# A change to a kernel

A Trainium2 kernel in Tile. Each change is traced through the code before it is run; then its result is given, and at the end why.

## The inputs

From the reference program:

~~~python
D_MODEL = 2048
BATCH = 1
SEQ = 256
DEPTH = 1
DEC_BATCH = 8
DEC_SEQ = 8
PAST_LEN = 2048
PAGE_SIZE = 128
MIX_WIDTH = D_MODEL
LRU_WIDTH = MIX_WIDTH // 2
LRU_BLOCKS = 8
LRU_BLOCK = LRU_WIDTH // LRU_BLOCKS
CONV_WIDTH = 4
LRU_C = 8.0
RWKV_WIDTH = MIX_WIDTH - LRU_WIDTH
RWKV_HEAD = 64
RWKV_HEADS = RWKV_WIDTH // RWKV_HEAD
DECAY_LORA = 64
A_LORA = 64
G_LORA = 160
SHIFT_WIDTH = 3 * RWKV_WIDTH + DECAY_LORA + A_LORA + G_LORA
P_TOTAL = 2 * LRU_WIDTH + SHIFT_WIDTH
RWKV_SPLITS = [RWKV_WIDTH, 2 * RWKV_WIDTH, 3 * RWKV_WIDTH,
               3 * RWKV_WIDTH + DECAY_LORA, 3 * RWKV_WIDTH + DECAY_LORA + A_LORA]
DECAY_SCALE = math.exp(-0.5)
N_MEM = 256
X_HEADS = 4
X_HEAD_DIM = D_MODEL // X_HEADS
D_FF = 4 * D_MODEL
LN_EPS = 1e-5
GN_EPS = 64e-5
ALPHA = (2 * DEPTH) ** 0.25
BETA = (8 * DEPTH) ** -0.25
kernel_name = "hymba_rglru_rwkv7_memxattn_step"
~~~

The reference program's inputs, by name, type and shape:

~~~text
x_prompt: float32 [1, 256, 2048]
x_sample: float32 [8, 8, 2048]
mem_prompt: float32 [1, 256, 2048]
cache_mem_k: float32 [1, 8, 256, 4, 512]
cache_mem_v: float32 [1, 8, 256, 4, 512]
state_lru_h: float32 [1, 8, 1024]
state_lru_conv: float32 [1, 8, 3, 1024]
state_rwkv_S: float32 [1, 8, 16, 64, 64]
state_rwkv_shift: float32 [1, 8, 3360]
w_in: float32 [1, 2048, 5408]
lru_conv_w: float32 [1, 4, 1024]
lru_conv_b: float32 [1, 1024]
lru_wa: float32 [1, 8, 128, 128]
lru_ba: float32 [1, 1024]
lru_wx: float32 [1, 8, 128, 128]
lru_bx: float32 [1, 1024]
lru_L: float32 [1, 1024]
rwkv_mu: float32 [1, 3360]
rwkv_w0: float32 [1, 1024]
rwkv_w_up: float32 [1, 64, 1024]
rwkv_a0: float32 [1, 1024]
rwkv_a_up: float32 [1, 64, 1024]
rwkv_g_up: float32 [1, 160, 1024]
rwkv_k_k: float32 [1, 1024]
rwkv_k_a: float32 [1, 1024]
rwkv_r_k: float32 [1, 16, 64]
rwkv_ln_w: float32 [1, 1024]
rwkv_ln_b: float32 [1, 1024]
w_out: float32 [1, 2048, 2048]
ln1_g: float32 [1, 2048]
ln1_b: float32 [1, 2048]
xa_wq: float32 [1, 2048, 2048]
xa_wk: float32 [1, 2048, 2048]
xa_wv: float32 [1, 2048, 2048]
xa_wo: float32 [1, 2048, 2048]
ln2_g: float32 [1, 2048]
ln2_b: float32 [1, 2048]
mlp_w1: float32 [1, 2048, 8192]
mlp_w2: float32 [1, 8192, 2048]
ln3_g: float32 [1, 2048]
ln3_b: float32 [1, 2048]
~~~

## The kernel

This version passes the check below. Parts that the changes do not touch are left out, as marked.

~~~python
import math
from contextlib import ExitStack
import numpy as np
import concourse.bass as bass
import concourse.tile as tile
from concourse import mybir
F32 = mybir.dt.float32
F32R = mybir.dt.float32r
AF = mybir.ActivationFunctionType
ALU = mybir.AluOpType
AX = mybir.AxisListType
PSUM = bass.MemoryType.PSUM
DRAM = bass.MemoryType.DRAM
D = 2048
NTOK = 320
NP = 256
KT = 16
HD = 64
NPAIR = 8
ALPHA = 2.0 ** 0.25
DECAY = math.exp(-0.5)
LN_EPS = 1e-5
GN_EPS = 64e-5
XSCALE = 512 ** -0.5
LRU_C = 8.0
T_CODE = [24, 25, 26]
WIN_TILES = []
# ... lines 28 to 30 left out
def _groups(n, first):
    g, m = [], 0
    while m < n:
        s = first if m == 0 else 1
        g.append((m, s))
        m += s
    return g
G_IN = _groups(len(WIN_TILES), 4)
G_SQ = _groups(16, 4)
G_V = [(0, 4), (4, 4), (8, 4), (12, 4)]
G_WO = [(0, 4), (4, 2)] + [(m, 1) for m in range(6, 16)]
C_ID, C_BO, C_ONE, C_ML, C_MU = 0, 128, 256, 384, 384 + 320
C_BM = C_MU + 256
C_MB = C_BM + 8
C_N = C_MB + 64
def _const_block():
# ... lines 47 to 53 left out
    same = (t[:, None] // 8 == t[None, :] // 8).astype(np.float32)
# ... lines 55 to 57 left out
    c[:, C_ML:C_ML + 320] = np.tile(ml.reshape(64, 320), (2, 1))
    c[:, C_MU:C_MU + 256] = np.tile(mu.reshape(64, 256), (2, 1))
    c[:, C_BM:C_BM + 8] = (p[:, None] % 64 // 8 == np.arange(8)[None, :])
    off = (t[:, None] // 32 == t[None, :] // 32) & (t[:, None] // 16 > t[None, :] // 16)
    c[:, C_MB:C_MB + 64] = np.tile(off, (2, 1))
    return c
VEC = {}
_n = 0
# ... lines 66 to 71 left out
NVEC = _n
DER = {}
# ... lines 74 to 78 left out
NDER = _n
NTMP = 18
NPB = 3
MARGIN = 0.3
KSTEP = 0.0
class Sched:
    def __init__(self):
        self.clock = 0.0
        self.free = {"V": 0.0, "A": 0.0, "G": 0.0}
        self.tasks = []
        self.cur = None
    def account(self, e, op, a, k):
        out = a[0] if a else k["out"]
        n = 1
        for d in out.shape[1:]:
            n *= d
        if e == "T":
            m = a[1].shape[-1]
            if a[1].dtype == F32R:
                c = max(n / 2400.0, 0.107)
            else:
                c = max(m / 128 * 0.214, 4 * n / 2400.0)
                c *= 0.3 if m <= 32 else 0.75 if m <= 64 else 1.0
            self.clock += c
            if self.cur is not None:
                self.cur.t = max(self.cur.t, self.clock + 0.2)
            return
        if e == "V":
            c = 0.06 + 5.5e-3 * n if op == "reciprocal" else 0.12 + 1.06e-3 * n
        elif e == "A":
            c = 0.22 + 0.75e-3 * n
        else:
            c = 0.15 + 2.1e-3 * n
        t = self.clock if self.cur is None else max(self.clock, self.cur.t)
        end = max(self.free[e], t) + c
        self.free[e] = end
        if self.cur is not None:
            self.cur.t = end + 0.1
    def dma(self, t=2.5):
        if self.cur is not None:
            self.cur.t = max(self.clock, self.cur.t) + t
    def add(self, gen, name=None, after=0.0):
        self.tasks.append(Task(gen, name, self.clock + after))
    def alive(self, name):
        return any(t.name == name for t in self.tasks)
    def step(self, task):
        prev, self.cur = self.cur, task
        task.t = max(task.t, self.clock)
        try:
            x = next(task.gen)
            task.pe = x == PE
            if x and x != PE:
                task.t = max(task.t, self.clock) + x
        except StopIteration:
            self.tasks.remove(task)
        self.cur = prev
    def tick(self, budget=2.0):
        c0 = self.clock
        moved = True
        while moved:
            moved = False
            for task in list(self.tasks):
                if task not in self.tasks:
                    continue
                if task.pe:
                    ok = task.t + MARGIN <= self.clock and self.clock - c0 <= budget
                else:
                    ok = task.t <= self.clock + 0.1
                if ok:
                    self.step(task)
                    moved = True
    def drain(self, upto=None):
        while self.tasks and (upto is None or self.alive(upto)):
            t = min(self.tasks, key=lambda t: t.t)
            if t.pe:
                self.clock = max(self.clock, t.t)
            self.step(t)
class Task:
    def __init__(self, gen, name, t):
        self.gen, self.name, self.t, self.pe = gen, name, t, True
PE = "PE"
class Eng:
    def __init__(self, eng, e, sch):
        self._x = (eng, e, sch)
    def __getattr__(self, op):
        eng, e, sch = self._x
        f = getattr(eng, op)
        def call(*a, **k):
            r = f(*a, **k)
            sch.account(e, op, a, k)
            return r
        return call
class Stream:
    def __init__(self, nc, sch, A, V, G, raw, hp, lp, srcs, ahead_load, ahead_conv):
        self.nc, self.sch, self.A, self.V, self.G = nc, sch, A, V, G
        self.raw, self.hp, self.lp = raw, hp, lp
        self.srcs = srcs
        self.al, self.ac = ahead_load, ahead_conv
        self.n_load = self.n_conv = 0
        self.r, self.c = {}, {}
        self.on_pool = lambda k: False
    def load(self):
        k = self.n_load
        t = self.raw.tile([128, 1024], F32, name="wraw")
        self.nc.sync.dma_start(t, self.srcs[k])
        self.r[k] = t
        self.n_load += 1
    def conv(self):
        k = self.n_conv
        t = self.r.pop(k)
        h = self.hp.tile([128, 1024], F32R, name="wh")
        l = self.lp.tile([128, 1024], F32R, name="wl")
        cur, self.sch.cur = self.sch.cur, None
        self.A.copy(h, t)
        if self.on_pool(k):
            self.G.tensor_tensor(l, t, h.bitcast(F32), op=ALU.subtract)
        else:
            self.V.tensor_sub(l, t, h.bitcast(F32))
        self.sch.cur = cur
        self.c[k] = (h, l)
        self.n_conv += 1
    def get(self, i):
        while self.n_load < min(len(self.srcs), i + 1 + self.al):
            self.load()
        while self.n_conv < min(self.n_load, i + 1 + min(i, self.ac)):
            self.conv()
        return self.c.pop(i)
def body(ctx, tc, I, O):
    nc = tc.nc
    ctx.enter_context(tc.manual_schedule())
    sch = Sched()
    V, A, G, T = (Eng(e, n, sch) for e, n in ((nc.vector, "V"), (nc.scalar, "A"), (nc.gpsimd, "G"), (nc.tensor, "T")))
    mult, add, sub, mx = ALU.mult, ALU.add, ALU.subtract, ALU.max
    cst = ctx.enter_context(tc.tile_pool(name="cst", bufs=1))
    up = ctx.enter_context(tc.tile_pool(name="units", bufs=1))
    rawp = ctx.enter_context(tc.tile_pool(name="wraw", bufs=4))
    hp = ctx.enter_context(tc.tile_pool(name="wh", bufs=3))
    lp = ctx.enter_context(tc.tile_pool(name="wl", bufs=3))
    psp = ctx.enter_context(tc.tile_pool(name="ps", bufs=8, space=PSUM))
    drp = ctx.enter_context(tc.tile_pool(name="dr", bufs=1, space=DRAM))
    def ax():
        return psp.tile([128, 512], F32, name="ps")
    K = cst.tile([128, C_N], F32, name="K")
    W = cst.tile([128, NVEC], F32, name="W")
    E = cst.tile([128, NDER], F32, name="E")
# ... lines 224 to 226 left out
    ML = K[:, C_ML:C_ML + 320].rearrange("p (c s) -> p c s", c=5)
    MU = K[:, C_MU:C_MU + 256].rearrange("p (c a t) -> p c a t", c=2, a=2)
    BM = K[:, C_BM:C_BM + 8]
    MB = K[:, C_MB:C_MB + 64]
    def vec(name, i, w=1):
        return W[:, VEC[name] + i:VEC[name] + i + w]
    def der(name, i=0, w=1):
        return E[:, DER[name] + i:DER[name] + i + w]
    sh_out = cst.tile([128, 27, 9], F32, name="sh_out")
    cv_out = cst.tile([128, 8, 9, 3], F32, name="cv_out")
    h_out = cst.tile([128, 8, 9], F32, name="h_out")
    srcs = []
    base = {}
    def reg(key, name, i0, n):
        base[key] = len(srcs)
        srcs.extend(I[name][i0 + i] for i in range(n))
# ... lines 243 to 253 left out
    st = Stream(nc, sch, A, V, G, rawp, hp, lp, srcs, 3, 2)
    def mm_piece(i, p, g, act, N, ps, after=None):
        h, l = st.get(i)
        kpp = 8 // g
        for j in range(kpp):
# ... lines 259 to 268 left out
            if after is not None:
                after(kt)
    def mm_group(first, g, act, N, after=None):
        ps = [ax() for _ in range(g)]
        for p in range(2 * g):
            mm_piece(first + p, p, g, act, N, ps, after)
        return ps
    def linear(name, groups, act, N, epilogue, last=None):
        pos = base[name]
        for m0, g in groups:
            ps = mm_group(pos, g, act, N, last if (m0, g) == groups[-1] else None)
            pos += 2 * g
            for i in range(g):
                epilogue(m0 + i, ps[i])
    def unit(i, n=NTOK, dt=F32R):
        return up.tile([128, 4, n], dt, tag=f"u{i}", name=f"u{i}")
    class Act:
        def __init__(self, units, n=NTOK, prod=None):
            self.H = [None] * 4
            self.L = [None] * 4
            self.units, self.n, self.prod = units, n, prod
            self.made = 0
            self.ahead = 2
        def need(self, kt):
            if self.prod is not None:
                while self.made <= min(kt, KT - 1):
                    self.prod(self.made)
                    self.made += 1
        def _get(self, kt):
            q = kt // 4
            if self.H[q] is None:
                self.H[q] = self.units[2 * q](self.n)
                self.L[q] = self.units[2 * q + 1](self.n)
            return q, kt % 4
        def h(self, kt):
            q, r = self._get(kt)
            return self.H[q][:, r, :]
        def l(self, kt):
            q, r = self._get(kt)
            return self.L[q][:, r, :]
        def __call__(self, kt):
            return self.h(kt), self.l(kt)
        def put(self, kt, raw, pool=False):
            h, l = self(kt)
            A.copy(h, raw)
            if pool:
                G.tensor_tensor(l, raw, h.bitcast(F32), op=sub)
            else:
                V.tensor_sub(l, raw, h.bitcast(F32))
    U = [lambda n, i=i: unit(i, n) for i in range(12)]
    Yraw = [unit(8 + i, dt=F32) for i in range(4)]
    def yt(m):
        return Yraw[m // 4][:, m % 4, :]
# ... lines 322 to 336 left out
        A.activation(t0, t0, AF.Exp, scale=-1.0)
        yield
        V.tensor_scalar(t1, t0, 2.0, None, op0=add)
# ... lines 340 to 350 left out
        V.scalar_tensor_tensor(t3, t2, 2.0, t3, op0=mult, op1=add)
        V.tensor_scalar(der("sp8", 0, 8), t3, LRU_C, None, op0=mult)
        V.tensor_scalar(der("nsp8", 0, 8), t3, -LRU_C, None, op0=mult)
    mk = drp.tile([16, 128, NP], F32, name="mk")
    mv = drp.tile([128, 2, D], F32, name="mv")
    with ExitStack() as mx_ctx:
        tp = mx_ctx.enter_context(tc.tile_pool(name="tmp", bufs=NTMP))
        pp = mx_ctx.enter_context(tc.tile_pool(name="pair", bufs=NPB))
        p2 = mx_ctx.enter_context(tc.tile_pool(name="pair2", bufs=2))
        p1 = mx_ctx.enter_context(tc.tile_pool(name="one", bufs=1))
        def tmp(n=NTOK):
            return tp.tile([128, 352], F32, name="t")[:, :n]
        xr = {}
        def x_tile(kt):
            xr[kt] = t = tmp()
            nc.sync.dma_start(t, I["x"][kt // 2][:, kt % 2, :])
            if kt % 2 and st.n_load < 4:
                st.load()
            if kt == 7:
                nc.sync.dma_start(W, I["vecs"])
                nc.sync.dma_start(K, I["cst"])
        def x_prod(kt):
            while len(xr) < min(kt + 4, KT):
                x_tile(len(xr))
            X.put(kt, xr[kt], pool=kt % 2 == 1)
            if kt == 12:
                sch.add(derive(), "der", 1.0)
        X = Act(U[0:8], prod=x_prod)
        x_tile(0)
        st.load()
        code = p1.tile([128, NTOK], F32, name="code")
        sg = p1.tile([128, 2, NTOK], F32, name="sg")
        d1 = p1.tile([128, NTOK], F32, name="d1")
        nc.gpsimd.memset(d1, 0.0)
        MS = 64 * 16 + 16
        bm = [drp.tile([45 * MS], F32, name=f"bm{i}") for i in range(2)]
        bx = [drp.tile([45 * MS], F32, name=f"bx{i}") for i in range(2)]
# ... lines 388 to 390 left out
        def blocks(t, h):
            return bass.AP(tensor=t.tensor, offset=t.offset + 4 * h * MS, ap=[[64, 64], [8 * MS, 5], [1, 64]])
        def diag(t):
            return bass.AP(tensor=t.tensor, offset=t.offset, ap=[[MS, 40], [64, 16], [1, 16]])
        def shifted(j, ps, out):
            ue = tmp(329)
            us = ue[:, 257:329].rearrange("p (b t) -> p b t", t=9)
            G.memset(ue[:, 0:1], 0.0)
            G.tensor_copy(us[:, :, 0:1], vec("sh", 8 * j, 8).unsqueeze(2))
            A.copy(ue[:, 1:257], ps[:, :NP])
            A.copy(us[:, :, 1:9], ps[:, NP:NTOK].rearrange("p (b t) -> p b t", t=8))
            dd = tmp(329)
            G.tensor_tensor(dd[:, 0:328], ue[:, 0:328], ue[:, 1:329], op=sub)
            V.scalar_tensor_tensor(out[:, :NP], dd[:, :NP], vec("mu", j), ue[:, 1:257], op0=mult, op1=add)
            V.scalar_tensor_tensor(out[:, NP:NTOK].rearrange("p (b t) -> p b t", t=8),
                                   dd[:, 257:329].rearrange("p (b t) -> p b t", t=9)[:, :, 0:8],
                                   vec("mu", j), us[:, :, 1:9], op0=mult, op1=add)
            G.tensor_copy(sh_out[:, j, 0:1], ue[:, 256:257])
            G.tensor_copy(sh_out[:, j, 1:9], us[:, :, 8:9].rearrange("p b o -> p (b o)"))
        def codes(i, ps):
            z = tmp()
            shifted(24 + i, ps, z)
            if i == 0:
                A.activation(code[0:64], z[0:64], AF.Tanh)
                A.copy(code[64:128], z[64:128])
            else:
                o = sg[:, i - 1, :]
                A.activation(o, z, AF.Tanh, scale=0.5)
                V.tensor_scalar(o, o, 0.5, 0.5, op0=mult, op1=add)
        def starts(ap):
            return [ap[:, 0:NP].rearrange("p (c t) -> p c t", t=64)[:, :, 0],
                    ap[:, NP:NTOK].rearrange("p (b t) -> p b t", t=8)[:, :, 0]]
        def c5(ap):
            return ap.rearrange("p (c t) -> p c t", t=64)
        HS = (slice(0, 64), slice(64, 128))
        LW = {}
        def loras(p):
            LW[p] = p2.tile([128, 128], F32, name="lw")
            nc.sync.dma_start(LW[p], I["lora"][p, :, 0])
        def mm(o, a, b, start=True, stop=True):
            T.matmul(o, a, b, start=start, stop=stop, skip_group_check=True)
        def rwkv(p, zr, zk, zv):
            lw = LW.pop(p)
            k2 = tmp()
            A.activation(k2, zk, AF.Square, scale=vec("kk", p))
            pw, pa = ax(), ax()
            T.matmul(pw[:, :NTOK], lw[0:64, :], code[0:64, :], start=True, stop=True)
            T.matmul(pa[:, :NTOK], lw[64:128, :], code[64:128, :], start=True, stop=True)
            yield
            th, w, wi = tmp(), tmp(), tmp()
            A.activation(th, pw[:, :NTOK], AF.Tanh, scale=0.5, bias=der("w0h", p))
            A.activation(w, th, AF.Exp, scale=-0.5 * DECAY, bias=der("mdec"))
            A.activation(wi, th, AF.Exp, scale=0.5 * DECAY, bias=der("pdec"))
            ta, km = th, tmp()
            A.activation(ta, pa[:, :NTOK], AF.Tanh, scale=0.5, bias=der("a0h", p))
            A.activation(km, ta, AF.Identity, scale=der("ka2", p), bias=der("ka1", p))
            for a, b in zip(starts(d1), starts(w)):
                G.tensor_copy(a, b)
# ... lines 449 to 455 left out
            rk = tmp()
            V.scalar_tensor_tensor(rk, zr, vec("rk", p), km, op0=mult, op1=mult)
            kk = k2
            V.tensor_scalar(kk, pn[:, :NTOK], 1e-24, None, op0=mx)
# ... lines 460 to 464 left out
            bv = pp.tile([128, NTOK], F32, name="bv")
# ... lines 466 to 468 left out
            V.reciprocal(kk, kk)
            V.scalar_tensor_tensor(kk, zk, vec("kk", p), kk, op0=mult, op1=mult)
            yield
            G.tensor_tensor(wi, wi, kk, op=mult)
            G.tensor_tensor(kk, kk, ta, op=mult)
            AR = pp.tile([128, 5, 2, 64], F32, name="AR")
            BK = p1.tile([128, 5, 2, 64], F32, name="BK")
            sch.cur.t -= 1.6
            V.reciprocal(Pi, P)
            V.tensor_mul(BK[:, :, 1, :], c5(km), c5(Pi))
# ... lines 479 to 485 left out
            M1 = pp.tile([128, 5, 64], F32, name="M1")
# ... lines 487 to 490 left out
            PT = pp.tile([128, 12], F32, name="PT")
# ... lines 492 to 499 left out
            BT = pp.tile([128, 4, 2, 64], F32, name="BT")
# ... lines 501 to 507 left out
            VT = pp.tile([128, 4, 64], F32, name="VT")
# ... lines 509 to 515 left out
            N1 = pp.tile([128, 4, 64], F32, name="N1")
# ... lines 517 to 524 left out
            MN = pp.tile([128, 4, 2, 64], F32, name="MN")
# ... lines 526 to 529 left out
            G4 = pp.tile([128, 2, 2, 64], F32, name="G4")
            B4 = pp.tile([128, 2, 64], F32, name="B4")
            UV = pp.tile([128, 2, 64], F32, name="UV")
# ... lines 533 to 545 left out
            lg = p2.tile([128, 2, 128], F32, name="lg")
            nc.sync.dma_start(lg, I["lora"][p, :, 1:3])
            S0 = p2.tile([128, 8, 64], F32, name="S0")
# ... lines 549 to 551 left out
            XT = inv["XT"]
# ... lines 553 to 556 left out
            S = None
            for c in range(4):
# ... lines 559 to 563 left out
                R = p2.tile([128, 64], F32, name="R")
                V.tensor_copy(R, pr[:, 0:64])
                if c:
                    ts_ = p2.tile([128, 64], F32, name="ts")
# ... lines 568 to 571 left out
                Uc = p2.tile([128, 64], F32, name="U")
# ... lines 573 to 577 left out
                Sn = p2.tile([128, 64], F32, name="S")
# ... lines 579 to 588 left out
                S = Sn
# ... lines 590 to 620 left out
        def invert(p, M1, res):
# ... lines 622 to 626 left out
            Mp = p1.tile([40, 16, 16], F32, name="Mp")
            Xp = p1.tile([40, 16, 16], F32, name="Xp")
            tt = p1.tile([40, 64], F32, name="tt")
# ... lines 630 to 632 left out
            Mb = p1.tile([128, 5, 64], F32, name="Mb")
# ... lines 634 to 648 left out
            Xn = p1.tile([128, 5, 64], F32, name="Xn")
# ... lines 650 to 652 left out
            XT = p2.tile([128, 5, 64], F32, name="XT")
# ... lines 654 to 656 left out
            Q = [slice(32 * g, 32 * g + 32) for g in range(4)]
# ... lines 658 to 662 left out
            Z = p1.tile([128, 5, 32], F32, name="Z")
# ... lines 664 to 681 left out
            Z = p1.tile([128, 5, 32], F32, name="Z")
# ... lines 683 to 694 left out
        def sample(p, S0, AR, XT, G4, B4, UV, PT, res):
            lo = HS[1]
            RO = p1.tile([128, 2, 2, 64], F32, name="RO")
# ... lines 698 to 711 left out
            R = p1.tile([128, 64], F32, name="R4")
# ... lines 713 to 719 left out
            um = [p1.tile([128, 8, 64], F32, name=f"um{i}") for i in range(2)]
# ... lines 721 to 742 left out
        def lru_load(i):
            if i < 8:
                lru["w", i] = p2.tile([128, 2, 128], F32, name="lruw")
                nc.sync.dma_start(lru["w", i], I["lru_w"][i])
        def lru_task(i, ue):
# ... lines 748 to 766 left out
            r, ti = tmp(), tmp()
            A.activation(r, pa[:, :NTOK], AF.Exp, scale=-1.0, bias=der("nba", i))
            A.activation(ti, px[:, :NTOK], AF.Tanh, scale=0.5, bias=der("bxh", i))
            lru_load(i + 1)
            yield
# ... lines 772 to 775 left out
            a, ta = tmp(), tmp()
            A.activation(a, r, AF.Exp, scale=der("nsp8", i))
            A.activation(ta, r, AF.Tanh, scale=der("sp8", i))
            A.activation(r, a, AF.Square)
            yield
            V.scalar_tensor_tensor(r, r, 1.0, ta, op0=add, op1=mult)
            yield
            A.activation(r, r, AF.Sqrt, scale=0.25)
            yield
            G.tensor_tensor(r, r, ti, op=mult)
            a0 = a[:, NP:NTOK].rearrange("p (b t) -> p b t", t=8)[:, :, 0]
            r0 = r[:, NP:NTOK].rearrange("p (b t) -> p b t", t=8)[:, :, 0]
            t8 = p1.tile([128, 8], F32, name="t8")
            G.tensor_tensor(t8, a0, vec("h0", 8 * i, 8), op=mult)
            G.tensor_tensor(r0, r0, t8, op=add)
            G.memset(a0, 0.0)
# ... lines 792 to 795 left out
            nc.gpsimd.tensor_copy(h_out[:, i, 1:9], h[:, NP:NTOK].rearrange("p (b t) -> p b t", t=8)[:, :, 7])
            while ("u", i) not in lru:
                yield 1.0
            u = lru.pop(("u", i))
            q = r
            yield
# ... lines 802 to 805 left out
            yield
            A.activation(q, q, AF.Tanh, scale=math.sqrt(2.0 / math.pi))
            yield
            V.scalar_tensor_tensor(q, q, 1.0, u, op0=add, op1=mult)
            V.scalar_tensor_tensor(yt(i), q, 0.5, h, op0=mult, op1=mult)
        z = {}
        def on_win(m, ps):
            kind, i = WIN_TILES[m]
            if m == 3:
                sch.drain("der")
            if kind == "c":
                codes(i, ps)
            elif kind in "rkv":
                t = tmp()
                shifted({"r": 0, "k": 8, "v": 16}[kind] + i, ps, t)
                z[kind, i] = t
                if kind == "v":
                    sch.drain(("rwkv", i - NPB))
                    sch.add(rwkv(i, z.pop(("r", i)), z.pop(("k", i)), z.pop(("v", i))), ("rwkv", i), 2.0)
                elif kind == "r":
                    loras(i)
            elif kind == "x":
                ue = tmp(347)
                us = ue[:, 259:347].rearrange("p (b t) -> p b t", t=11)
                G.memset(ue[:, 0:3], 0.0)
                G.tensor_copy(us[:, :, 0:3], vec("cv", 24 * i, 24).rearrange("p (b t) -> p b t", t=3))
                A.copy(ue[:, 3:259], ps[:, :NP])
                A.copy(us[:, :, 3:11], ps[:, NP:NTOK].rearrange("p (b t) -> p b t", t=8))
                sch.drain(("lru", i - 1))
                sch.add(lru_task(i, ue), ("lru", i), 1.0)
            else:
                u = tmp()
                A.copy(u, ps[:, :NTOK])
                lru["u", i] = u
        lru_load(0)
        st.on_pool = lambda k: k % 3 == 2
        def mem_prod(kt):
            t = tmp(NP)
            nc.sync.dma_start(t, I["mem"][kt // 4][:, kt % 4, :])
            Mm.put(kt, t, pool=kt % 2 == 1)
        Mm = Act(U[0:8], NP, prod=mem_prod)
        linear("w_in", G_IN, X, NTOK, on_win, lambda kt: Mm.need(kt) if kt % 4 == 3 and kt < 15 else None)
        st.on_pool = lambda k: False
        def on_k(m, ps):
            t = tmp(NP)
            A.copy(t, ps[:, :NP])
            nc.gpsimd.dma_start(mk[m], t)
            nc.gpsimd.dma_start(O["mem_k"][m], t)
        linear("wk", G_SQ, Mm, NP, on_k)
        sch.drain()
        nc.gpsimd.dma_start(O["shift"], sh_out)
        nc.gpsimd.dma_start(O["conv"], cv_out)
        nc.gpsimd.dma_start(O["lru_h"], h_out)
    def v_group(g, first, pool):
        ps = [ax() for _ in range(2)]
        for p in range(8):
            h, l = st.get(first + p)
            for j in range(2):
                kt = 2 * p + j
                wh, wl = h[:, j * 512:j * 512 + 512], l[:, j * 512:j * 512 + 512]
                for m in range(2):
                    sch.tick()
                    s = slice(m * 128, m * 128 + 128)
                    T.matmul(ps[m], Mm.h(kt)[:, s], wh, start=(kt == 0), stop=False)
                    T.matmul(ps[m], Mm.h(kt)[:, s], wl, start=False, stop=False)
                    T.matmul(ps[m], Mm.l(kt)[:, s], wh, start=False, stop=(kt == KT - 1))
        for m in range(2):
            t = pool.tile([128, 512], F32, name="av", bufs=1)
            A.copy(t, ps[m])
            nc.gpsimd.dma_start(mv[:, m, g * 512:g * 512 + 512], t)
            nc.gpsimd.dma_start(O["mem_v"][:, m, g * 512:g * 512 + 512], t)
    class Norm:
        def __init__(self, pool, gname, bname, dt):
            self.d = dt
            self.s1 = pool.tile([128, NTOK], F32, name="s1", bufs=1)
            self.s2 = pool.tile([128, NTOK], F32, name="s2", bufs=1)
            self.cb = pool.tile([128, NTOK], F32, name="cb", bufs=1)
            self.pool, self.gn, self.bn = pool, gname, bname
        def at(self, m):
            return self.d[m // 4][:, m % 4, :]
        def seen(self, m):
            d = self.at(m)
            if m == 0:
                p = ax()
                T.matmul(p[:, :NTOK], ones, d, start=True, stop=True)
                A.activation(self.cb, p[:, :NTOK], AF.Copy, scale=1.0 / 128)
            if m == KT - 1:
                self.p1, self.p2 = ax()[:, :NTOK], ax()[:, :NTOK]
                T.matmul(self.p1, ones, self.s1, start=True, stop=False)
                T.matmul(self.p2, ones, self.s2, start=True, stop=False)
            V.tensor_sub(d, d, self.cb)
            if m == 0:
                G.tensor_copy(self.s1, d)
                A.activation(self.s2, d, AF.Square)
            else:
                q = self.pool.tile([128, NTOK], F32, name="sq", bufs=2)
                A.activation(q, d, AF.Square)
                if m < KT - 1:
                    G.tensor_tensor(self.s1, self.s1, d, op=add)
                    V.tensor_add(self.s2, self.s2, q)
                else:
                    T.matmul(self.p1, ones, d, start=False, stop=True)
                    T.matmul(self.p2, ones, q, start=False, stop=True)
                    A.activation(der("t0"), der("eps"), AF.Sqrt)
        def finish(self):
            rs = self.s2
            A.activation(self.cb, self.p1, AF.Square, scale=1.0 / D)
            V.scalar_tensor_tensor(rs, self.p2, 1.0 / D, self.cb, op0=mult, op1=sub)
            A.activation(self.s1, self.p1, AF.Copy, scale=1.0 / D)
            A.activation(rs, rs, AF.Sqrt, bias=der("eps"))
            V.reciprocal(rs, rs)
        def out(self, m, pool=False):
            d = self.at(m)
            e = G if pool else V
            e.tensor_tensor(d, d, self.s1, op=sub)
            e.tensor_tensor(d, d, self.s2, op=mult)
            A.activation(d, d, AF.Identity, scale=vec(self.gn, m), bias=vec(self.bn, m))
            return d
    def dtiles():
        return [unit(8 + i, dt=F32) for i in range(4)]
    rp = ctx.enter_context(tc.tile_pool(name="runits", bufs=1, reuse_waits="tile"))
    RU = [lambda n, i=i: rp.tile([128, 4, n], F32R, tag=f"r{i}", name=f"r{i}") for i in range(8)]
    with ExitStack() as c:
        wp = c.enter_context(tc.tile_pool(name="n1", bufs=2, reuse_waits="tile"))
        sp = c.enter_context(tc.tile_pool(name="soft", bufs=1, reuse_waits="tile"))
        cp = c.enter_context(tc.tile_pool(name="cache", bufs=4, reuse_waits="tile"))
        Y = Act(RU, prod=lambda kt: Y.put(kt, yt(kt), pool=kt % 2 == 1))
        def ahead(act):
            for kt in range(KT):
                act.need(kt)
                sch.cur.t = min(sch.free["A"], sch.free["V"])
                yield
        sch.add(ahead(Y))
        for g in range(3):
            v_group(g, base["wv"] + 8 * g, sp)
        n1 = Norm(wp, "g1", "b1", dtiles())
        xres = {}
        def on_out(m, ps):
            for k in range(m, min(m + 2, KT)):
                if k not in xres:
                    xres[k] = wp.tile([128, NTOK], F32, name="rs")
                    nc.gpsimd.dma_start(xres[k], I["x"][k // 2][:, k % 2, :])
            V.scalar_tensor_tensor(n1.at(m), xres[m], ALPHA, ps[:, :NTOK], op0=mult, op1=add)
            n1.seen(m)
        linear("w_out", G_SQ, Y, NTOK, on_out)
        n1.finish()
        X1 = Act(RU, prod=lambda m: X1.put(m, n1.out(m), pool=True))
        sch.add(ahead(X1), None, 6.0)
        v_group(3, base["wv3"], sp)
        At = Act(U[0:8])
        At.ahead = 0
        def softmax(ps, pr):
            mxt = sp.tile([128, 8], F32, name="mx")
            sv = ps.rearrange("p (g m) -> p g m", g=2)
            V.tensor_reduce(mxt[:, 0:2], sv, axis=AX.X, op=ALU.max)
            V.tensor_scalar(mxt[:, 2:4], mxt[:, 0:2], -XSCALE, None, op0=mult)
            sch.cur.t += 0.6
            yield
            for g in range(2):
                A.activation(pr[:, g, :], sv[:, g, :], AF.Exp, scale=XSCALE, bias=mxt[:, 2 + g:3 + g],
                             accum_out=mxt[:, 4 + g:5 + g])
            yield
# ... lines 968 to 970 left out
        def attend_prompt(h, q):
# ... lines 972 to 979 left out
            yield
            while sch.alive(("attp", h - 1)):
                yield 0.5
            vt_ = ring["v"][9 * h]
            pr = sp.tile([128, 2, 256], F32, name="pr")
            yield from softmax(ps, pr)
            yield PE
            pt = ax()
# ... lines 988 to 992 left out
            prT = sp.tile([128, 2, 256], F32, name="prT")
            A.copy(prT, pt.rearrange("p (m t) -> p m t", m=2))
            yield PE
            for d2 in range(2):
# ... lines 997 to 1002 left out
                for dd in range(2):
                    kk_ = 4 * h + 2 * d2 + dd
                    o = pa[:, dd * 256:dd * 256 + 256]
                    A.copy(At.h(kk_)[:, :NP], o)
                    V.tensor_sub(At.l(kk_)[:, :NP], o, At.h(kk_)[:, :NP].bitcast(F32))
                sch.cur.t = sch.clock
# ... lines 1009 to 1011 left out
        def attend_sample(h, q):
# ... lines 1013 to 1024 left out
            pr = sp.tile([128, 2, 256], F32, name="prs")
# ... lines 1026 to 1033 left out
            prT = sp.tile([128, 2, 256], F32, name="prTs")
            A.copy(prT, pt.rearrange("p (m t) -> p m t", m=2))
            yield PE
            for g2 in range(2):
# ... lines 1038 to 1046 left out
                av = sp.tile([128, 512], F32, name="av", bufs=1)
                A.copy(av, pa)
                yield PE
                pt = ax()
# ... lines 1051 to 1055 left out
                for g in range(4):
                    hh = At.H[h][:, :, c0 + 8 * g:c0 + 8 * g + 8]
                    A.copy(hh, v[:, :, 40 * g:40 * g + 8])
                    V.tensor_sub(At.L[h][:, :, c0 + 8 * g:c0 + 8 * g + 8], v[:, :, 40 * g:40 * g + 8],
                                 hh.bitcast(F32))
# ... lines 1061 to 1064 left out
        def load_k():
            if len(ring["k"]) < len(order):
                h, b = order[len(ring["k"])]
                t = cp.tile([128, 4, 256], F32, name="kc")
                nc.gpsimd.dma_start(t, mk[4 * h:4 * h + 4].rearrange("k p m -> p k m") if b < 0 else I["cache_k"][h, b])
                ring["k"].append(t)
        def load_v():
            if len(ring["v"]) < len(order):
                h, b = order[len(ring["v"])]
                t = cp.tile([128, 2, 512], F32, name="vc")
                nc.gpsimd.dma_start(t, mv[:, :, h * 512:h * 512 + 512] if b < 0 else I["cache_v"][h, b])
                ring["v"].append(t)
        for _ in range(4):
            load_k()
            load_v()
        def on_q(m, ps):
            h = m // 4
            q = sp.tile([128, NTOK], F32, name="q", bufs=6)
            qs.setdefault(h, []).append(q)
            A.copy(q, ps[:, :NTOK])
            if m % 4 == 3:
                At.h(4 * h)
                q = qs.pop(h)
                sch.add(attend_prompt(h, q), ("attp", h), 3.0)
                sch.add(attend_sample(h, q), ("atts", h), 4.0)
        linear("wq", G_SQ, X1, NTOK, on_q)
        def at_need(kt):
            if kt == 12:
                sch.drain()
        At.prod = at_need
        def residual(nm, pool, Xa, m, ps):
            t = pool.tile([128, NTOK], F32, name="rs")
            V.scalar_tensor_tensor(t, Xa.h(m).bitcast(F32), ALPHA, ps, op0=mult, op1=add)
            V.scalar_tensor_tensor(nm.at(m), Xa.l(m).bitcast(F32), ALPHA, t, op0=mult, op1=add)
            nm.seen(m)
        n2 = Norm(wp, "g2", "b2", dtiles())
        def on_wo(m, ps):
            residual(n2, wp, X1, m, ps[:, :NTOK])
        ps = [ax() for _ in range(6)]
        for i0, n in ((0, 6), (8, 3), (6, 2), (11, 1)):
# ... lines 1105 to 1109 left out
        base["wo"] = base["wo", 12]
        linear("wo", G_WO[2:], At, NTOK, on_wo)
        n2.finish()
        X2 = Act(RU, prod=lambda m: X2.put(m, n2.out(m), pool=True))
        X2.need(3)
    with ExitStack() as c:
        hb = c.enter_context(tc.tile_pool(name="hid", bufs=1, reuse_waits="tile"))
        wp = c.enter_context(tc.tile_pool(name="n3", bufs=2, reuse_waits="tile"))
        HU = [lambda n, i=i: hb.tile([128, 4, n], F32R, name=f"h{i}") for i in range(8)]
        n3 = None
        for ch in range(4):
            H = Act(U[0:8] if ch % 2 == 0 else HU)
            def on_1(m, ps):
                r = wp.tile([128, NTOK], F32, name="r1")
                A.activation(r, ps[:, :NTOK], AF.Relu)
                G.tensor_tensor(r, r, r, op=mult)
                H.put(m, r)
            def on_2(m, ps):
                a = n3.at(m)
                p = ps[:, :NTOK]
                if ch == 0:
                    t = wp.tile([128, NTOK], F32, name="rs")
                    V.scalar_tensor_tensor(t, X2.h(m).bitcast(F32), ALPHA, p, op0=mult, op1=add)
                    V.scalar_tensor_tensor(a, X2.l(m).bitcast(F32), ALPHA, t, op0=mult, op1=add)
                else:
                    V.tensor_add(a, a, p)
                if ch == 3:
                    n3.seen(m)
            linear(("w1", ch), G_SQ, X2, NTOK, on_1)
            if n3 is None:
                n3 = Norm(wp, "g3", "b3", dtiles())
            linear(("w2", ch), G_SQ, H, NTOK, on_2)
        n3.finish()
        for m in range(KT):
            nc.sync.dma_start(O["y"][m], n3.out(m, pool=m % 8 in (1, 4, 6)))
def _pieces(w, groups):
    out = []
    for m0, g in groups:
        s = w[:, m0 * 128:(m0 + g) * 128].reshape(2 * g, 8 // g, 128, g * 128)
        out.append(s.transpose(0, 2, 1, 3).reshape(2 * g, 128, 1024))
    return np.concatenate(out, 0)
def _cols(v):
    return np.ascontiguousarray(v.reshape(-1, 128).T)
def _layout(a):
    f = np.float32
# ... lines 1155 to 1160 left out
    base = 2048
    codes = np.zeros((D, 384), f)
    codes[:, :288] = w[:, base + 3072:]
    tiles = {"x": 0, "g": 1024, "r": base, "k": base + 1024, "v": base + 2048}
    cols = [codes[:, i * 128:i * 128 + 128] if k == "c" else w[:, tiles[k] + i * 128:tiles[k] + i * 128 + 128]
            for k, i in WIN_TILES]
    r["w_in"] = _pieces(np.concatenate(cols, 1), G_IN)
# ... lines 1168 to 1192 left out
    v = np.zeros((128, NVEC), f)
    def put(name, x):
        v[:, VEC[name]:VEC[name] + x.shape[1]] = x
    put("mu", _cols(mu))
# ... lines 1197 to 1210 left out
_OUTS = {"y": (16, 128, NTOK), "mem_k": (16, 128, NP), "mem_v": (128, 2, D), "lru_h": (128, 8, 9),
# ... lines 1212 to 1225 left out
def kernel(**inputs):
    import concourse.bacc as _bacc
    from concourse.bass_utils import run_bass_kernel_spmd as _run
    arrays = _layout({k: np.asarray(v) for k, v in inputs.items()})
    nc = _bacc.Bacc("TRN2", target_bir_lowering=False, num_devices=1)
    I = {k: nc.dram_tensor("in_" + k, x.shape, mybir.dt.from_np(x.dtype), kind="ExternalInput").ap()
         for k, x in arrays.items()}
    O = {k: nc.dram_tensor("out_" + k, s, F32, kind="ExternalOutput").ap() for k, s in _OUTS.items()}
    with tile.TileContext(nc) as tc, ExitStack() as ctx:
        body(ctx, tc, I, O)
    r = _run(nc, [{"in_" + k: x for k, x in arrays.items()}], core_ids=[0])
    return _unlayout({k: r.results[0]["out_" + k] for k in _OUTS})
~~~

## The check

Each version is built for the chip and then run in the instruction-level simulator with its race detector on. The run must end, and the outputs must be finite and agree with the reference within bounds. A version can fail by a data race, a semaphore race, a deadlock, NaN or inf, wrong values, a read of memory that it has not written, or a refusal by the build. The simulator fills memory that was never written with NaN and refuses most reads of bytes that still belong to an earlier tile. Tile gives a tile its slot at its first write; tiles of one tag take their slots in the order in which the code first writes them, while other ready work may be reordered; a deadlock over slots is found when the kernel is built. The race detector takes semaphore waits and drains, with what follows from them, as order. Queue order serves between TensorE's matmuls and transposes, except in the row-tile case below; on another engine it does not order a compute instruction's write after an earlier compute instruction's read, whatever the distance. It also counts as data races, when nothing orders them, two engines on one PSUM bank and 32-partition quadrant, reads included; two matmuls from different row tiles of one tiling mode into one bank and quadrant; and two Pool instructions in which different Q7 cores both read or both write the same 16 partitions, the cores being counted from each operand's start partition. A wait on an engine's compute instruction covers its earlier compute instructions. Most reads of SBUF or PSUM bytes last written under another tensor's name are refused, padding included.

## Change 1, to the kernel above

~~~diff
--- before.py
+++ after.py
@@ -80,6 +80,7 @@
 NTMP = 18
 NPB = 3
 MARGIN = 0.3
+QUEUE = 0.7
 KSTEP = 0.0
 class Sched:
     def __init__(self):
@@ -87,6 +88,7 @@
         self.free = {"V": 0.0, "A": 0.0, "G": 0.0}
         self.tasks = []
         self.cur = None
+        self.poll = lambda: None
     def account(self, e, op, a, k):
         out = a[0] if a else k["out"]
         n = 1
@@ -117,8 +119,12 @@
     def dma(self, t=2.5):
         if self.cur is not None:
             self.cur.t = max(self.clock, self.cur.t) + t
-    def add(self, gen, name=None, after=0.0):
-        self.tasks.append(Task(gen, name, self.clock + after))
+    def add(self, gen, name=None, after=0.0, eng=None):
+        self.tasks.append(Task(gen, name, self.clock + after, eng is None, eng))
+    def run(self, gen, name=None):
+        task = Task(gen, name, self.clock)
+        self.tasks.append(task)
+        self.step(task)
     def alive(self, name):
         return any(t.name == name for t in self.tasks)
     def step(self, task):
@@ -127,13 +133,15 @@
         try:
             x = next(task.gen)
             task.pe = x == PE
-            if x and x != PE:
+            task.eng = x if x in self.free else None
+            if isinstance(x, float):
                 task.t = max(task.t, self.clock) + x
         except StopIteration:
             self.tasks.remove(task)
         self.cur = prev
     def tick(self, budget=2.0):
         c0 = self.clock
+        self.poll()
         moved = True
         while moved:
             moved = False
@@ -144,6 +152,8 @@
                     ok = task.t + MARGIN <= self.clock and self.clock - c0 <= budget
                 else:
                     ok = task.t <= self.clock + 0.1
+                    if task.eng:
+                        ok = ok and self.free[task.eng] <= self.clock + QUEUE
                 if ok:
                     self.step(task)
                     moved = True
@@ -154,8 +164,8 @@
                 self.clock = max(self.clock, t.t)
             self.step(t)
 class Task:
-    def __init__(self, gen, name, t):
-        self.gen, self.name, self.t, self.pe = gen, name, t, True
+    def __init__(self, gen, name, t, pe=True, eng=None):
+        self.gen, self.name, self.t, self.pe, self.eng = gen, name, t, pe, eng
 PE = "PE"
 class Eng:
     def __init__(self, eng, e, sch):
@@ -177,6 +187,20 @@
         self.n_load = self.n_conv = 0
         self.r, self.c = {}, {}
         self.on_pool = lambda k: False
+        self.pend = []
+        sch.poll = self.poll
+    def poll(self, upto=None):
+        while self.pend:
+            k, t, h, l, when = self.pend[0]
+            if when > self.sch.clock and (upto is None or k > upto):
+                return
+            self.pend.pop(0)
+            cur, self.sch.cur = self.sch.cur, None
+            if self.on_pool(k):
+                self.G.tensor_tensor(l, t, h.bitcast(F32), op=ALU.subtract)
+            else:
+                self.V.tensor_sub(l, t, h.bitcast(F32))
+            self.sch.cur = cur
     def load(self):
         k = self.n_load
         t = self.raw.tile([128, 1024], F32, name="wraw")
@@ -190,11 +214,8 @@
         l = self.lp.tile([128, 1024], F32R, name="wl")
         cur, self.sch.cur = self.sch.cur, None
         self.A.copy(h, t)
-        if self.on_pool(k):
-            self.G.tensor_tensor(l, t, h.bitcast(F32), op=ALU.subtract)
-        else:
-            self.V.tensor_sub(l, t, h.bitcast(F32))
         self.sch.cur = cur
+        self.pend.append((k, t, h, l, self.sch.free["A"]))
         self.c[k] = (h, l)
         self.n_conv += 1
     def get(self, i):
@@ -202,6 +223,7 @@
             self.load()
         while self.n_conv < min(self.n_load, i + 1 + min(i, self.ac)):
             self.conv()
+        self.poll(i)
         return self.c.pop(i)
 def body(ctx, tc, I, O):
     nc = tc.nc
@@ -401,21 +423,25 @@
             A.copy(us[:, :, 1:9], ps[:, NP:NTOK].rearrange("p (b t) -> p b t", t=8))
             dd = tmp(329)
             G.tensor_tensor(dd[:, 0:328], ue[:, 0:328], ue[:, 1:329], op=sub)
+            G.tensor_copy(sh_out[:, j, 0:1], ue[:, 256:257])
+            G.tensor_copy(sh_out[:, j, 1:9], us[:, :, 8:9].rearrange("p b o -> p (b o)"))
+            if j >= 24:
+                yield
             V.scalar_tensor_tensor(out[:, :NP], dd[:, :NP], vec("mu", j), ue[:, 1:257], op0=mult, op1=add)
             V.scalar_tensor_tensor(out[:, NP:NTOK].rearrange("p (b t) -> p b t", t=8),
                                    dd[:, 257:329].rearrange("p (b t) -> p b t", t=9)[:, :, 0:8],
                                    vec("mu", j), us[:, :, 1:9], op0=mult, op1=add)
-            G.tensor_copy(sh_out[:, j, 0:1], ue[:, 256:257])
-            G.tensor_copy(sh_out[:, j, 1:9], us[:, :, 8:9].rearrange("p b o -> p (b o)"))
         def codes(i, ps):
             z = tmp()
-            shifted(24 + i, ps, z)
+            yield from shifted(24 + i, ps, z)
+            yield
             if i == 0:
                 A.activation(code[0:64], z[0:64], AF.Tanh)
                 A.copy(code[64:128], z[64:128])
             else:
                 o = sg[:, i - 1, :]
                 A.activation(o, z, AF.Tanh, scale=0.5)
+                yield
                 V.tensor_scalar(o, o, 0.5, 0.5, op0=mult, op1=add)
         def starts(ap):
             return [ap[:, 0:NP].rearrange("p (c t) -> p c t", t=64)[:, :, 0],
@@ -430,6 +456,8 @@
         def mm(o, a, b, start=True, stop=True):
             T.matmul(o, a, b, start=start, stop=stop, skip_group_check=True)
         def rwkv(p, zr, zk, zv):
+            while sch.alive("codes"):
+                yield 0.5
             lw = LW.pop(p)
             k2 = tmp()
             A.activation(k2, zk, AF.Square, scale=vec("kk", p))
@@ -814,10 +842,11 @@
             if m == 3:
                 sch.drain("der")
             if kind == "c":
-                codes(i, ps)
+                sch.run(codes(i, ps), "codes")
             elif kind in "rkv":
                 t = tmp()
-                shifted({"r": 0, "k": 8, "v": 16}[kind] + i, ps, t)
+                for _ in shifted({"r": 0, "k": 8, "v": 16}[kind] + i, ps, t):
+                    pass
                 z[kind, i] = t
                 if kind == "v":
                     sch.drain(("rwkv", i - NPB))
@@ -890,10 +919,13 @@
                 T.matmul(p[:, :NTOK], ones, d, start=True, stop=True)
                 A.activation(self.cb, p[:, :NTOK], AF.Copy, scale=1.0 / 128)
             if m == KT - 1:
+                sch.drain(self.gn)
                 self.p1, self.p2 = ax()[:, :NTOK], ax()[:, :NTOK]
                 T.matmul(self.p1, ones, self.s1, start=True, stop=False)
                 T.matmul(self.p2, ones, self.s2, start=True, stop=False)
             V.tensor_sub(d, d, self.cb)
+            if m < KT - 1:
+                yield "A"
             if m == 0:
                 G.tensor_copy(self.s1, d)
                 A.activation(self.s2, d, AF.Square)
@@ -902,11 +934,13 @@
                 A.activation(q, d, AF.Square)
                 if m < KT - 1:
                     G.tensor_tensor(self.s1, self.s1, d, op=add)
-                    V.tensor_add(self.s2, self.s2, q)
+                    G.tensor_tensor(self.s2, self.s2, q, op=add)
                 else:
                     T.matmul(self.p1, ones, d, start=False, stop=True)
                     T.matmul(self.p2, ones, q, start=False, stop=True)
                     A.activation(der("t0"), der("eps"), AF.Sqrt)
+        def add(self, m):
+            sch.run(self.seen(m), self.gn if m < KT - 1 else None)
         def finish(self):
             rs = self.s2
             A.activation(self.cb, self.p1, AF.Square, scale=1.0 / D)
@@ -921,6 +955,19 @@
             e.tensor_tensor(d, d, self.s2, op=mult)
             A.activation(d, d, AF.Identity, scale=vec(self.gn, m), bias=vec(self.bn, m))
             return d
+    def normed(nm, Xa, name):
+        Xa.prod = lambda m: sch.drain((name, m))
+        def make(m):
+            d = nm.at(m)
+            V.tensor_sub(d, d, nm.s1)
+            V.tensor_mul(d, d, nm.s2)
+            yield "A"
+            A.activation(d, d, AF.Identity, scale=vec(nm.gn, m), bias=vec(nm.bn, m))
+            A.copy(Xa.h(m), d)
+            yield "G"
+            G.tensor_tensor(Xa.l(m), d, Xa.h(m).bitcast(F32), op=sub)
+        for m in range(KT):
+            sch.add(make(m), (name, m), sch.free["V"] - sch.clock, "V")
     def dtiles():
         return [unit(8 + i, dt=F32) for i in range(4)]
     rp = ctx.enter_context(tc.tile_pool(name="runits", bufs=1, reuse_waits="tile"))
@@ -946,11 +993,11 @@
                     xres[k] = wp.tile([128, NTOK], F32, name="rs")
                     nc.gpsimd.dma_start(xres[k], I["x"][k // 2][:, k % 2, :])
             V.scalar_tensor_tensor(n1.at(m), xres[m], ALPHA, ps[:, :NTOK], op0=mult, op1=add)
-            n1.seen(m)
+            n1.add(m)
         linear("w_out", G_SQ, Y, NTOK, on_out)
         n1.finish()
-        X1 = Act(RU, prod=lambda m: X1.put(m, n1.out(m), pool=True))
-        sch.add(ahead(X1), None, 6.0)
+        X1 = Act(RU)
+        normed(n1, X1, "x1")
         v_group(3, base["wv3"], sp)
         At = Act(U[0:8])
         At.ahead = 0
@@ -1096,7 +1143,7 @@
             t = pool.tile([128, NTOK], F32, name="rs")
             V.scalar_tensor_tensor(t, Xa.h(m).bitcast(F32), ALPHA, ps, op0=mult, op1=add)
             V.scalar_tensor_tensor(nm.at(m), Xa.l(m).bitcast(F32), ALPHA, t, op0=mult, op1=add)
-            nm.seen(m)
+            nm.add(m)
         n2 = Norm(wp, "g2", "b2", dtiles())
         def on_wo(m, ps):
             residual(n2, wp, X1, m, ps[:, :NTOK])
@@ -1110,8 +1157,8 @@
         base["wo"] = base["wo", 12]
         linear("wo", G_WO[2:], At, NTOK, on_wo)
         n2.finish()
-        X2 = Act(RU, prod=lambda m: X2.put(m, n2.out(m), pool=True))
-        X2.need(3)
+        X2 = Act(RU)
+        normed(n2, X2, "x2")
     with ExitStack() as c:
         hb = c.enter_context(tc.tile_pool(name="hid", bufs=1, reuse_waits="tile"))
         wp = c.enter_context(tc.tile_pool(name="n3", bufs=2, reuse_waits="tile"))
@@ -1119,11 +1166,19 @@
         n3 = None
         for ch in range(4):
             H = Act(U[0:8] if ch % 2 == 0 else HU)
+            def hidden(m, ps):
+                r = wp.tile([128, NTOK], F32, name="r1", bufs=4)
+                A.activation(r, ps[:, :NTOK], AF.Relu)
+                yield "G"
+                G.tensor_tensor(r, r, r, op=mult)
+                yield "A"
+                A.copy(H.h(m), r)
+                yield "V"
+                V.tensor_sub(H.l(m), r, H.h(m).bitcast(F32))
             def on_1(m, ps):
-                r = wp.tile([128, NTOK], F32, name="r1")
-                A.activation(r, ps[:, :NTOK], AF.Relu)
-                G.tensor_tensor(r, r, r, op=mult)
-                H.put(m, r)
+                sch.run(hidden(m, ps), ("h", m))
+            H.prod = lambda kt: sch.drain(("h", kt))
+            H.ahead = 0
             def on_2(m, ps):
                 a = n3.at(m)
                 p = ps[:, :NTOK]
@@ -1134,7 +1189,7 @@
                 else:
                     V.tensor_add(a, a, p)
                 if ch == 3:
-                    n3.seen(m)
+                    n3.add(m)
             linear(("w1", ch), G_SQ, X2, NTOK, on_1)
             if n3 is None:
                 n3 = Norm(wp, "g3", "b3", dtiles())
~~~

### Trace

1. The diff, in order.
   - `QUEUE`, `poll`, `add(..., eng)`, `run`, `task.eng` and the gate in `tick`: Python bookkeeping only, which fixes the order of issue.
   - `Stream.pend`/`poll`: the write of `wl` (tag of 3 slots) is issued later. It reads `wraw` (4 slots) and `wh` (3 slots).
   - `shifted`/`codes` become generators: `ue`, `dd`, `z` from tag "t" (18 slots), plus `code`, `sg`, `sh_out`.
   - `rwkv` waits for "codes".
   - `Norm.seen` becomes a generator: `s1`, `s2`, `cb`, `sq`. The `s2` add moves to Pool, and `add` is new.
   - `normed` replaces the producers of X1 and X2 (tiles r0..r7).
   - `hidden`: `r1` with `bufs=4`, writing `H`. `H.prod` drains by name.

2. Does any step of a generator skip its first part? `run` appends a task and steps it at once, so everything before the first yield is issued at the old place. In `shifted` both `A.copy` reads of `ps` stand before the yield. In `hidden` the Relu reads `ps` before `yield "G"`. In `residual` and `on_out` the PSUM reads precede `nm.add(m)`. No PSUM tile is read late, so the 8 slots of "ps" are held no longer.

3. Does deferring `wl` break the three-slot or four-slot rings? Take `get(0)`: `load` brings `n_load` to 4 and `conv` makes piece 0 only, since `min(0, 2)` is 0. Then `self.poll(0)` issues the subtraction of 0, because `k > upto` is false. `get(1)` loads piece 4 into the slot of `wraw` 0, whose last read was issued in `get(0)`. It then converts 1 and 2, and `poll(1)` forces `wl` 1. In `get(10)`, piece 13 takes the `wraw` slot of 9, and piece 12 takes the `wh` slot of 9. The subtraction of 9 was forced in `get(9)`, and its matmuls come from the previous piece. `pend` is FIFO, so `wl` tiles are first written in order. At the end `n_load` stops at `len(srcs)` and each `get(i)` still flushes to `i`. No matmul reads an unwritten `l`. The body of `mm_piece` is partly left out, but its `h, l = st.get(i)` is printed and stands first.

4. Can the codes be read before they are written? `rwkv` starts with `while sch.alive("codes"): yield 0.5`, and a finished generator is removed only at `StopIteration`, after the last `V.tensor_scalar`. The three code tasks share that name and `alive` uses `any`. In `drain`, the waiting task's time grows by 0.5 each turn, so the codes get the smaller time and finish. `z` receives its slot at the deferred write. The codes hold at most 3 tiles each, 9 of 18. The x tiles have all been put by the end of the first group, since that group walks all 16 kt. Whether the shifted timing of `lru_task` and others fits 18 slots rests partly on lines left out; the printed lines show no growth there after the codes.

5. Could `seen(1)` add to `s1` before `seen(0)` copies it? `seen(0)` issues the matmul, `cb` and `V.tensor_sub`, and its time becomes that V end + 0.1. `seen(1)` issues its subtraction later on V, and `free["V"]` only grows, so its time is larger. Both carry the same gate "A". `tick` walks the list in order and `drain` picks the smaller time, so 0 goes first. The same holds at m = 7 against 8. `s1` and `s2` are then read by the matmuls of m = 15 after `sch.drain(self.gn)`.

6. That drain runs inside a running generator, which is itself in `self.tasks` under the name None. Could `min` pick it and raise "generator already executing"? This needs a task "g1" still alive with a time above that of the new task, which is the clock. The single-tile group of m = 15 costs 48 matmuls of 0.133 µs, 6.4 µs. The A work per tile is two conversions of 0.99 plus one square of 0.46. `seen(14)` needs `free["A"] <= clock + 0.7`, which is met within that span if `mm_piece` ticks as `v_group` does; that line is left out. If one were alive with a past time, it would be the smaller and chosen first. The concern is possible but improbable.

7. Is X1 or X2 read before its deferred writes? `Xa.prod` drains `(name, m)`, and `need` walks `made` upward to kt. At kt = 0 `("x1", 0)` must be gone, so `A.copy(Xa.h)` and the Pool subtraction are issued; the same holds at kt = 15. `residual` reads X1 at m after all 16 were consumed by wq. r0..r7 take new X1 tiles only once w_out has issued its reads of Y. X2 takes them after the last `residual`.

8. `X2.need(3)` is gone, so every make task of "x2" runs after the first `with` closes, reading `s1`, `s2` of pool "n1". Could the new pools overwrite them first? The first write into pool "n3" is the Relu into `r1` in `on_1(0)`, after the first group of w1, which walks all 16 kt and so drains ("x2", 15). `HU` is first written in ch = 1. Every old read is therefore issued before any reuse, and `reuse_waits="tile"` has it to wait on. Before the change, tiles m from 4 upwards could already be produced inside the second block by the lazy producer.

9. Can five `r1` tiles be alive? Group (0, 4) runs `on_1` for 0..3 with no tick between: 4 tiles, 4 slots. The Relu of m = 4 comes after 6.4 µs of matmuls. Task 0 needs Pool (0.82), A copy (0.46) and V (0.46) behind four Relus (about 1.8) and conversions, about 3 to 4 µs including gates. So at least one tile has its last read issued. From m = 5 on, one tile arrives per 6.4 µs. With two slots this would have been a cycle on ScalarE; four cover it. In ch = 0, the make tasks add 0.92 µs of A per kt, 2.8 µs per piece with the conversion against 3.2 µs of PE, so the backlog at the start is small.

10. Does `hidden` see the wrong `H`? It binds late, but w2 needs kt 0..15 and `H.prod` drains each ("h", kt) before `H` is rebound. `H.ahead = 0` avoids early drains.

11. Space: `r1` adds 2 × 1280 = 2560 bytes in the last phase. Units 61440, rings 16384 + 12288 + 12288, r 40960, hid 40960, n3 14080, K 4128, and outputs 2124 make 204652, before W and E, whose widths are left out. Usable is about 208 KiB = 212992 bytes by the Trainium skill's SBUF page. About 8,200 bytes remain for W and E: room for about 2,000 floats. The visible uses of `vec` (27 + 216 + 192 + 64 + 96 and several of 8) come to roughly 700, so it fits.

12. Engine legality: the `s2` add on Pool has SBUF operands only, as do the Pool subtractions in `normed` and the multiply in `hidden`. The Trainium skill bars Pool from PSUM, and none is touched. All start at partition 0.

13. Weighing: all deferred work is forced before its first reader. The riskiest new accesses are `r1`, closed by `bufs=4` against the initial burst of four, and the reads of `s1`/`s2` after their pool closes, closed by the drain through `Xa.prod` before `on_1(0)`. What remains is the unseen tick and slot timing of the "t" tag. The forecast is that the version passes.

Verdict before the run: it passes the check (chance of passing: 82 in 100).

### Result

The version passed the check.

## Why change 1 passed

A near version deadlocked:

~~~text
DeadlockException: Deadlock detected!
Tile sq_12130 (needed by I-12131, InstActivation from kernel.py::177) is waiting for a slot of tag 'sq' (without tag= or offset=, a tile's tag is its name) of pool 'n1' (bufs=2); all of that tag's slots are held by sq_12099, sq_12115.
Tile wraw_12244 (needed by I-12245, InstDMACopy from kernel.py::207) is waiting for a slot of tag 'wraw' (without tag= or offset=, a tile's tag is its name) of pool 'wraw' (bufs=4); all of that tag's slots are held by wraw_12104, wraw_12143, wraw_12177, wraw_12214.
If the tiles on a line above must be live at the same time, raise bufs= for their tag or give some of them another tag.
[cut]
~~~

From that version to this one:

~~~diff
--- before.py
+++ after.py
@@ -934,7 +934,6 @@
                 A.activation(q, d, AF.Square)
                 if m < KT - 1:
-                    yield "V"
                     G.tensor_tensor(self.s1, self.s1, d, op=add)
-                    V.tensor_add(self.s2, self.s2, q)
+                    G.tensor_tensor(self.s2, self.s2, q, op=add)
                 else:
                     T.matmul(self.p1, ones, d, start=False, stop=True)
~~~

The weakest place is the life of `q` in `Norm.seen`. The tag has two slots (`name="sq", bufs=2`), and a tile takes its slot at its first write, `A.activation(q, d, AF.Square)`. In the passing version the task runs on without a yield to `G.tensor_tensor(self.s2, self.s2, q, op=add)`. The only reader for m < 15 is therefore issued before any other task can write a third `sq`. The earlier `yield "A"` stands before `q` exists and holds no slot.

The near version had `yield "V"` between the square and its reader. `sq_12099` and `sq_12115` were written while their adds were still unissued, and the activation I-12131 needed a third slot. The adds that would free one likely stood behind it in the order of issue. The four `wraw` tiles are likely the consequence: ScalarE was stopped, so their conversions could not run and the next load had no slot. The message does not say whether `n1` or `n2` was running; both use that pool.

The rule, from the message and the code: with the engines' order fixed by `manual_schedule()`, a tile's last reader must be issued before its tag needs one slot more than `bufs`, if otherwise that reader would stand behind the waiting write or behind work that depends on it. Removing the yield is what restores this; moving the add to Pool while keeping `yield "V"` was not run.

On a chip. No chip run of this version is shown, and a pass in the simulator leaves that open.

The trace in hindsight. The forecast was right, but the deciding place was not examined. Step 1 names `sq` and the move of the `s2` add to Pool; no later step counts the two slots of `sq` against the yields. Step 5 treats only the order of updates to `s1`, and step 9 makes the needed kind of count, but for `r1`. Step 11's sum of 204652 bytes and a remainder of about 8,200 hold. Steps 4, 6 and 9 rest partly on left-out lines: the tick in `mm_piece` and the slots of tag "t" in `lru_task` and other parts. The pass settles that no slot deadlock arises there, that the drain at m = 15 does not re-enter its own generator, and that `W` and `E` fit.

To carry over. When straight-line code becomes a generator, list for each yield the tiles already written but not yet read for the last time, and check that the tasks that can stand at that yield together need no more slots than the tag's `bufs`.
